# MLA softmax tail reworked: shift rows and sum reciprocals spread by one shared matmul helper, row sums taken after the value products, and an earlier weighing stage

A Trainium2 kernel in Tile, reviewed for correctness before it was run.

## The reference

~~~python
import jax
import jax.numpy as jnp
from jax import lax
import numpy as np
D_MODEL = 1024
BATCH = 1
SEQ = 1024
DEPTH = 1
GRID_W = 64
CTX_LEN = 256
N_HEADS_NA = 8
HEAD_DIM_NA = 64
WIN_H = 8
WIN_W = 16
NA_QCOLS = 16
NA_KCOLS = 32
N_HEADS_MLA = 8
MLA_Q_RANK = 768
MLA_KV_RANK = 256
MLA_NOPE_DIM = 64
MLA_ROPE_DIM = 32
MLA_V_DIM = 64
D_FF = 2816
ROPE_BASE = 10000.0
RMS_EPS = 1e-6
ATTN_QBLOCK = 128
N_MOD = 9
HALF_STEP = 0.5
NA_WIDTH = N_HEADS_NA * HEAD_DIM_NA
MLA_QK_DIM = MLA_NOPE_DIM + MLA_ROPE_DIM
IN_SPLITS = (NA_WIDTH, 2 * NA_WIDTH, 3 * NA_WIDTH, 3 * NA_WIDTH + MLA_Q_RANK,
             3 * NA_WIDTH + MLA_Q_RANK + MLA_KV_RANK,
             3 * NA_WIDTH + MLA_Q_RANK + MLA_KV_RANK + MLA_ROPE_DIM)
IN_COLS = IN_SPLITS[-1] + 2 * D_MODEL
kernel_name = 'hybrid_natten_mla_macaron_block'
def _rmsnorm(x, g):
    x32 = x.astype(jnp.float32)
    y = x32 * lax.rsqrt(jnp.mean(x32 * x32, axis=-1, keepdims=True) + RMS_EPS)
    return y.astype(x.dtype) * g
def _modnorm(x, g_pre, shift, scale):
    return _rmsnorm(x, g_pre) * (1 + scale) + shift
def _residual(x, y, g_post, gate, weight):
    return x + weight * gate * _rmsnorm(y, g_post)
def _swiglu(h, w1, w3, w2):
    return (jax.nn.silu(h @ w1) * (h @ w3)) @ w2
def _axial_angles(n_tokens):
    half = MLA_ROPE_DIM // 4
    freqs = ROPE_BASE ** (-jnp.arange(half, dtype=jnp.float32) / half)
    t = jnp.arange(n_tokens)
    rows = (t // GRID_W).astype(jnp.float32)
    cols = (t % GRID_W).astype(jnp.float32)
    return rows[:, None] * freqs, cols[:, None] * freqs
def _rope_axis(x, ang):
    half = x.shape[-1] // 2
    cos = jnp.cos(ang)[None, :, None, :].astype(x.dtype)
    sin = jnp.sin(ang)[None, :, None, :].astype(x.dtype)
    x1, x2 = x[..., :half], x[..., half:]
    return jnp.concatenate([x1 * cos - x2 * sin, x2 * cos + x1 * sin], axis=-1)
def _axial_rope(x, ang_r, ang_c):
    a = MLA_ROPE_DIM // 2
    return jnp.concatenate([_rope_axis(x[..., :a], ang_r), _rope_axis(x[..., a:], ang_c)], axis=-1)
def _project(h, w_in, b_gate, g_q, g_kv, w_uq, w_ukv):
    B, T, _ = h.shape
    qa, ka, va, cq, ckv, kr, gates = jnp.split(h @ w_in, IN_SPLITS, axis=-1)
    heads = lambda t, n: t.reshape(B, T, n, -1)
    q = heads(_rmsnorm(cq, g_q) @ w_uq, N_HEADS_MLA)
    kv = heads(_rmsnorm(ckv, g_kv) @ w_ukv, N_HEADS_MLA)
    g = jax.nn.sigmoid(gates + b_gate)
    return (heads(qa, N_HEADS_NA), heads(ka, N_HEADS_NA), heads(va, N_HEADS_NA),
            q[..., :MLA_NOPE_DIM], q[..., MLA_NOPE_DIM:],
            kv[..., :MLA_NOPE_DIM], kr[:, :, None, :], kv[..., MLA_NOPE_DIM:],
            g[..., :D_MODEL], g[..., D_MODEL:])
def _mla_q(q_nope, q_rope):
    return jnp.concatenate([q_nope, q_rope], axis=-1)
def _mla_k(k_nope, k_rope):
    k_rope = jnp.broadcast_to(k_rope, k_nope.shape[:-1] + (k_rope.shape[-1],))
    return jnp.concatenate([k_nope, k_rope], axis=-1)
def _attend(q, k, v):
    s = jnp.einsum('bqhd,bkhd->bhqk', q * q.shape[-1] ** -0.5, k).astype(jnp.float32)
    p = jax.nn.softmax(s, axis=-1).astype(v.dtype)
    return jnp.einsum('bhqk,bkhd->bqhd', p, v)
def _blocked_attention(q, k, v):
    B, S, H, dq = q.shape
    qb = q.reshape(B, S // ATTN_QBLOCK, ATTN_QBLOCK, H, dq).swapaxes(0, 1)
    out = lax.map(lambda qq: _attend(qq, k, v), qb)
    return out.swapaxes(0, 1).reshape(B, S, H, v.shape[-1])
def _na_column_tables():
    n_blk = GRID_W // NA_QCOLS
    j = np.arange(n_blk)
    k_start = np.clip(j * NA_QCOLS - WIN_W // 2, 0, GRID_W - NA_KCOLS)
    key_col = k_start[:, None] + np.arange(NA_KCOLS)
    q_col = j[:, None] * NA_QCOLS + np.arange(NA_QCOLS)
    w_start = np.clip(q_col - WIN_W // 2, 0, GRID_W - WIN_W)
    kc = key_col[:, None, :]
    valid = (kc >= w_start[..., None]) & (kc < w_start[..., None] + WIN_W)
    off = np.clip(kc - q_col[..., None], -(WIN_W - 1), WIN_W - 1) + (WIN_W - 1)
    return jnp.asarray(key_col, jnp.int32), jnp.asarray(valid), jnp.asarray(off, jnp.int32)
def _neighbourhood_attention(q, k, v, k_ctx, v_ctx, rpb, n_rows):
    B, S, H, d = q.shape
    kh = min(WIN_H, n_rows)
    n_blk = GRID_W // NA_QCOLS
    n_loc = kh * NA_KCOLS
    key_col, valid, col_off = _na_column_tables()
    grid = lambda t: t.reshape(B, n_rows, GRID_W, H, t.shape[-1])
    qg, kg, vg = grid(q * d ** -0.5), grid(k), grid(v)
    neg = jnp.finfo(jnp.float32).min
    def row(r):
        rs = jnp.clip(r - kh // 2, 0, n_rows - kh)
        q_r = lax.dynamic_index_in_dim(qg, r, axis=1, keepdims=False).reshape(B, n_blk, NA_QCOLS, H, d)
        k_b = jnp.moveaxis(lax.dynamic_slice_in_dim(kg, rs, kh, axis=1)[:, :, key_col], 2, 1)
        v_b = jnp.moveaxis(lax.dynamic_slice_in_dim(vg, rs, kh, axis=1)[:, :, key_col], 2, 1)
        row_off = rs + jnp.arange(kh) - r + (WIN_H - 1)
        bias = rpb[:, row_off[None, None, :, None], col_off[:, :, None, :]]
        s_loc = jnp.einsum('bjqhd,bjakhd->bhjqak', q_r, k_b).astype(jnp.float32) + bias.astype(jnp.float32)
        s_loc = jnp.where(valid[:, :, None, :], s_loc, neg).reshape(B, H, n_blk, NA_QCOLS, n_loc)
        s_ctx = jnp.einsum('bjqhd,bkhd->bhjqk', q_r, k_ctx).astype(jnp.float32)
        p = jax.nn.softmax(jnp.concatenate([s_loc, s_ctx], axis=-1), axis=-1).astype(v.dtype)
        p_loc = p[..., :n_loc].reshape(B, H, n_blk, NA_QCOLS, kh, NA_KCOLS)
        o = (jnp.einsum('bhjqak,bjakhd->bjqhd', p_loc, v_b)
             + jnp.einsum('bhjqk,bkhd->bjqhd', p[..., n_loc:], v_ctx))
        return o.reshape(B, GRID_W, H, v.shape[-1])
    out = lax.map(row, jnp.arange(n_rows))
    return jnp.moveaxis(out, 0, 1).reshape(B, S, H, v.shape[-1])
def _merge(o_na, o_mla, g_na, g_mla, w_o_na, w_o_mla, w_out):
    B, T = o_na.shape[:2]
    y = g_na * (o_na.reshape(B, T, -1) @ w_o_na) + g_mla * (o_mla.reshape(B, T, -1) @ w_o_mla)
    return y @ w_out
def setup_inputs(seed: int = 0) -> dict:
    key = jax.random.key(seed)
    ks = jax.random.split(key, 24)
    nrm = lambda k, shape, s: jax.random.normal(k, shape, jnp.float32) * s
    D = D_MODEL
    return {
        'x': nrm(ks[0], (BATCH, SEQ, D), 1.0),
        'c': nrm(ks[1], (BATCH, D), 1.0),
        'ctx': nrm(ks[2], (BATCH, CTX_LEN, D), 1.0),
        'c_ctx': nrm(ks[3], (D,), 1.0),
        'w_ada': nrm(ks[4], (DEPTH, D, N_MOD * D), 0.5 * D ** -0.5),
        'b_ada': nrm(ks[5], (DEPTH, N_MOD * D), 0.02),
        'norm_g': 1.0 + nrm(ks[6], (DEPTH, 6, D), 0.02),
        'ffn1_w1': nrm(ks[7], (DEPTH, D, D_FF), D ** -0.5),
        'ffn1_w3': nrm(ks[8], (DEPTH, D, D_FF), D ** -0.5),
        'ffn1_w2': nrm(ks[9], (DEPTH, D_FF, D), D_FF ** -0.5),
        'w_in': nrm(ks[10], (DEPTH, D, IN_COLS), D ** -0.5),
        'b_gate': nrm(ks[11], (DEPTH, 2 * D), 0.1),
        'g_q_lora': 1.0 + nrm(ks[12], (DEPTH, MLA_Q_RANK), 0.02),
        'g_kv_lora': 1.0 + nrm(ks[13], (DEPTH, MLA_KV_RANK), 0.02),
        'w_uq': nrm(ks[14], (DEPTH, MLA_Q_RANK, N_HEADS_MLA * MLA_QK_DIM), MLA_Q_RANK ** -0.5),
        'w_ukv': nrm(ks[15], (DEPTH, MLA_KV_RANK, N_HEADS_MLA * (MLA_NOPE_DIM + MLA_V_DIM)), MLA_KV_RANK ** -0.5),
        'rpb': nrm(ks[16], (DEPTH, N_HEADS_NA, 2 * WIN_H - 1, 2 * WIN_W - 1), 0.1),
        'w_o_na': nrm(ks[17], (DEPTH, NA_WIDTH, D), NA_WIDTH ** -0.5),
        'w_o_mla': nrm(ks[18], (DEPTH, N_HEADS_MLA * MLA_V_DIM, D), (N_HEADS_MLA * MLA_V_DIM) ** -0.5),
        'w_out': nrm(ks[19], (DEPTH, D, D), D ** -0.5),
        'ffn2_w1': nrm(ks[20], (DEPTH, D, D_FF), D ** -0.5),
        'ffn2_w3': nrm(ks[21], (DEPTH, D, D_FF), D ** -0.5),
        'ffn2_w2': nrm(ks[22], (DEPTH, D_FF, D), D_FF ** -0.5),
    }
def reference(x, c, ctx, c_ctx, w_ada, b_ada, norm_g, ffn1_w1, ffn1_w3, ffn1_w2, w_in, b_gate,
              g_q_lora, g_kv_lora, w_uq, w_ukv, rpb, w_o_na, w_o_mla, w_out, ffn2_w1, ffn2_w3, ffn2_w2):
    n_lat = x.shape[1]
    n_rows = n_lat // GRID_W
    ang_r, ang_c = _axial_angles(n_lat)
    h_ctx = ctx
    for l in range(DEPTH):
        last = l == DEPTH - 1
        m = jnp.split((jax.nn.silu(c) @ w_ada[l] + b_ada[l])[:, None, :], N_MOD, axis=-1)
        mc = jnp.split(jax.nn.silu(c_ctx) @ w_ada[l] + b_ada[l], N_MOD, axis=-1)
        g = norm_g[l]
        x = _residual(x, _swiglu(_modnorm(x, g[0], m[0], m[1]), ffn1_w1[l], ffn1_w3[l], ffn1_w2[l]),
                      g[1], m[2], HALF_STEP)
        h_ctx = _residual(h_ctx, _swiglu(_modnorm(h_ctx, g[0], mc[0], mc[1]), ffn1_w1[l], ffn1_w3[l], ffn1_w2[l]),
                          g[1], mc[2], HALF_STEP)
        pw = (w_in[l], b_gate[l], g_q_lora[l], g_kv_lora[l], w_uq[l], w_ukv[l])
        qa, ka, va, qn, qr, kn, kr, vb, ga, gb = _project(_modnorm(x, g[2], m[3], m[4]), *pw)
        cqa, cka, cva, cqn, cqr, ckn, ckr, cvb, cga, cgb = _project(_modnorm(h_ctx, g[2], mc[3], mc[4]), *pw)
        o_na = _neighbourhood_attention(qa, ka, va, cka, cva, rpb[l], n_rows)
        k_ctx_mla = _mla_k(ckn, ckr)
        q_mla = _mla_q(qn, _axial_rope(qr, ang_r, ang_c))
        k_mla = jnp.concatenate([k_ctx_mla, _mla_k(kn, _axial_rope(kr, ang_r, ang_c))], axis=1)
        v_mla = jnp.concatenate([cvb, vb], axis=1)
        o_mla = _blocked_attention(q_mla, k_mla, v_mla)
        y = _merge(o_na, o_mla, ga, gb, w_o_na[l], w_o_mla[l], w_out[l])
        x = _residual(x, y, g[3], m[5], 1.0)
        if not last:
            yc = _merge(_attend(cqa, cka, cva), _attend(_mla_q(cqn, cqr), k_ctx_mla, cvb),
                        cga, cgb, w_o_na[l], w_o_mla[l], w_out[l])
            h_ctx = _residual(h_ctx, yc, g[3], mc[5], 1.0)
            h_ctx = _residual(h_ctx, _swiglu(_modnorm(h_ctx, g[4], mc[6], mc[7]), ffn2_w1[l], ffn2_w3[l], ffn2_w2[l]),
                              g[5], mc[8], HALF_STEP)
        x = _residual(x, _swiglu(_modnorm(x, g[4], m[6], m[7]), ffn2_w1[l], ffn2_w3[l], ffn2_w2[l]),
                      g[5], m[8], HALF_STEP)
    return x
_drawn_inputs = setup_inputs
def setup_inputs(seed=0):
    import zlib
    import numpy as np
    out = dict(_drawn_inputs(seed))
    spreads = {}
    factors = {'norm_g': 5.431, 'b_gate': 5.141, 'g_q_lora': 8.0, 'g_kv_lora': 8.0, 'rpb': 8.0}
    for name, (base, spread) in spreads.items():
        noise = np.random.default_rng([zlib.crc32(name.encode()), seed]).standard_normal(out[name].shape)
        drawn = base * np.exp(spread * noise) if base else spread * noise
        out[name] = jnp.asarray(drawn.astype(out[name].dtype))
    for name, factor in factors.items():
        out[name] = (out[name] * factor).astype(out[name].dtype)
    return out
~~~

## The kernel before

This version passed the check below.

Parts that the change does not touch are left out, as marked.

~~~python
from contextlib import ExitStack
from itertools import chain
import concourse.bass as bass
import concourse.tile as tile
from concourse import mybir
from concourse._compat import with_exitstack
F32 = mybir.dt.float32
F32R = mybir.dt.float32r
BF16 = mybir.dt.bfloat16
AF = mybir.ActivationFunctionType
ALU = mybir.AluOpType
AX = mybir.AxisListType
P = 128
D = 1024
DFF = 2816
NF = DFF // P
NLAT = 1024
NCTX = 256
KD = D // P
NH = 8
QR = 768
QK = 96
EPS = 1e-6
MS = QK ** -0.5
GN = 14
TBUFS = 20
LEAD1, LEAD2, PLEAD = 18, 14, 12
NP = NF // 2
NEG = -3.0e38
FMIN = -3.4028235e38
KSTART = (0, 8, 24, 32)
BVAR = (0, 1, 1, 2)
CHUNKS = ((0, 512), (512, 512), (1024, 256))
# ... lines 34 to 36 left out
def hybrid_block(ctx: ExitStack, tc: tile.TileContext, a: dict, out: bass.AP):
    nc = tc.nc
    PSUM = bass.MemoryType.PSUM
    DRAM = bass.MemoryType.DRAM
    cp = ctx.enter_context(tc.tile_pool(name="consts", bufs=1))
    sp = ctx.enter_context(tc.tile_pool(name="stats", bufs=12))
    ps = ctx.enter_context(tc.tile_pool(name="ps", bufs=1, space=PSUM))
    dp = ctx.enter_context(tc.tile_pool(name="scratch", bufs=1, space=DRAM))
# ... lines 45 to 49 left out
    def open_pool(key, name, bufs, side):
        pools[key] = tc.alloc_tile_pool(name=nm(name), bufs=bufs, side=side, reuse_waits="tile")
# ... lines 52 to 54 left out
    def U(dt=F32, key="u"):
        return pools[key].tile([P, 1024], dt, tag="u", name=nm("x" + key))
    def V(dt=F32):
        return U(dt, "v")
    def W(dt=F32R):
        return pools["w"].tile([P, 1024], dt, tag="w", name=nm("w"))
    def T2(dt=F32, n=512):
        return pools["t"].tile([P, n], dt, tag="t", name=nm("t"))
    def X():
        return pools["x"].tile([P, 2560], F32, tag="x", name=nm("xp"))
    def ST(n=1):
        return sp.tile([P, n], F32, tag=f"st{n}", name=nm("st"))
    def DR(shape):
        n = nm("d")
        return dp.tile(shape, F32, tag=n, name=n)
    PBUFS = {"s": 3, "m": 3, "v": 2}
    def PB(tag):
        return ps.tile([P, 512], F32, tag=tag, name=nm("b" + tag), bufs=PBUFS[tag])
# ... lines 73 to 77 left out
    def const(name, shape, src=None, dt=F32):
        t = cp.tile(shape, dt, tag=name, name=name)
# ... lines 80 to 114 left out
    vec, act, pool = Engine(nc.vector), Engine(nc.scalar), Engine(nc.gpsimd)
    def mmul(o, s, m, start, stop):
        return pin(nc.tensor.matmul(o, s, m, start=start, stop=stop, skip_group_check=open_group[0]))
    def turn_(o, x, i):
        return pin(nc.tensor.transpose(o, x, i))
    def mm3(o, s, m, start, stop):
# ... lines 121 to 227 left out
    class AdaHalf:
# ... lines 229 to 237 left out
        def step(self, ks):
            if self.bank is None:
                self.bank = PB("v")
            for k in ks:
                for g in range(4):
                    mmul(self.bank[32 * g:32 * g + 32, :P], sc[:, k, :], self.r[k][:, g * P:(g + 1) * P],
                         start=(k == 0), stop=(k == KD - 1))
        def copy(self):
            self.rows = T2()
            vec.tensor_copy(self.rows[:, :P], self.bank[:, :P])
# ... lines 248 to 608 left out
    class Quarters:
        ORDER = (("a11", "b11"), ("a12", "b21"), ("s1", "t1"), ("s4", "b22"), ("s2", "t2"), ("s3", "t3"), ("a22", "t4"))
        BANKS = (("s", "s", "s", "m"), ("m", "m", "v", "v"))
        LAST = 4
# ... lines 613 to 716 left out
    RAW = 4
# ... lines 718 to 921 left out
    def gate1(v, *x):
        cols[f"g{v}"] = gate_rows(gcol[v], *x)
    o = d1_at + 4 * NP
    plan.spread(ada_steps((4,)), d1_at + 2, d1_at + 5 * NP)
# ... lines 926 to 958 left out
    def chain1(t):
# ... lines 960 to 962 left out
        def get():
            if not made:
                made.extend(residual_steps(ys[t], xin(t), lambda: cols["g0" if t < 8 else "g1"], True, ready[ci], key="u" if t < 4 else "v",
                                           after=(lambda: store(dst, ys[t])) if t < 8 else None))
            return made
# ... lines 968 to 979 left out
    def emit_q(i, ci, x, bank, late=False):
# ... lines 981 to 987 left out
        lv = lo.rearrange("p (j r c) -> p j r c", j=4, r=8)
        act.copy(hv, tv)
        vec.tensor_tensor(lv, tv, f32(hv), op=ALU.subtract)
        for s, x in enumerate((hi, lo)):
# ... lines 992 to 1001 left out
    def emit_cq(i, ci, x, bank):
        t, q = x, T2()
        if bank:
            t = T2()
            act.copy(t, x)
        act.activation(q, t, AF.Square)
        if ci in sq:
# ... lines 1009 to 1044 left out
    def fill0s():
        if not f0s:
            f0s.extend(h2.fill0(ready[0], cols["a1"], mod[3], 0))
        return f0s
    def fill1s():
        if not f1s:
            f1s.extend(h2.fill1(ready[1], cols["a1"], mod[3], 0, k21))
        return f1s
    plan_leads(plan, punits, PLEAD)
# ... lines 1054 to 1072 left out
    def hc2_step(k):
        if k == 0:
            hc2[0] = Rows()
            hsteps.extend(hc2[0].fill(xc2, cols["a1"], mod[3]))
        hsteps[k]()
    def htok(t, k):
# ... lines 1079 to 1084 left out
        return [y[:, (t % 4) * P:(t % 4 + 1) * P] for y in x]
    vws = [DR([NH, P, 256]) for _ in range(4)]
    vcs = DR([NH, P, P])
    cks = DR([NLAT + NCTX, 256])
    class Set:
# ... lines 1090 to 1127 left out
    def va_tile(s, t):
        pb = s.product(t)
        v = U()[:, :512]
        act.copy(v, pb)
        if t < 8:
            for j in range(4):
                for r in range(2):
                    row = 2 * t + r
                    o, q = 64 * r + KSTART[j], (row % 4) * 32
                    g = (row // 4) * 64
                    store(vws[j][:, q:q + 32, g:g + 64].rearrange("h p c -> p h c"),
                          v[o:o + 32, :].rearrange("p (h c) -> p h c", h=NH))
        else:
            g = (t - 8) * 64
            store(vcs[:, :, g:g + 64].rearrange("h p c -> p h c"), v.rearrange("p (h c) -> p h c", h=NH))
    def side_k(s, i):
        pb = PB("m")
# ... lines 1145 to 1169 left out
    def q_stat():
        pb = PB("v")
        for t in range(8):
            mmul(pb[:, t:t + 1], sq[t // 4][:, (t % 4) * P:(t % 4 + 1) * P], ones, True, True)
        ss, r = ST(8), ST(8)
        vec.tensor_copy(ss, pb[:, 0:8])
        pool.tensor_scalar(ss, ss, 1.0 / QR, EPS, op0=ALU.mult, op1=ALU.add)
        pool.tensor_tensor(r, ss, mhalf[:, 0:1].to_broadcast([P, 8]), op=ALU.pow)
        pool.tensor_scalar(ss, r, MS, None, op0=ALU.mult)
        qstat.extend((r, ss))
    plan.spread([q_stat], lat_at + 2, lat_at + 3)
    def rotate(x, cc, ss, nh):
# ... lines 1182 to 1184 left out
        v2 = t2[:, :nh * 32].rearrange("p (h c) -> p h c", h=nh)
        bc = lambda s: s.rearrange("p (o c) -> p o c", o=1).to_broadcast([P, nh, s.shape[-1]])
        vec.tensor_tensor(v1, x, bc(cc), op=ALU.mult)
        for ax in range(2):
# ... lines 1189 to 1217 left out
    def spill(pb, rows, n, dst, c0, scale=1.0):
        hi, lo = T2(F32R), T2(F32R)
        if scale == 1.0:
            act.copy(hi[:rows, :n], pb[:rows, :n])
            vec.tensor_tensor(lo[:rows, :n], pb[:rows, :n], f32(hi[:rows, :n]), op=ALU.subtract)
        else:
# ... lines 1224 to 1240 left out
    def latent_cols(ci, d0, d1, lat, key, cn):
        n = CHUNKS[ci][1]
        for d in range(d0, d1):
# ... lines 1244 to 1247 left out
            for i, t in enumerate(tiles_of(ci)):
                turn_(pb[:, i * P:(i + 1) * P], lat[t][:, (d - d0) * P:(d - d0 + 1) * P], ident)
            hi, lo = [x[:, o:o + n] for x in two]
            act.activation(hi, pb[:, :n], AF.Copy, scale=gqkv[:, d:d + 1])
# ... lines 1252 to 1292 left out
    def q_heads(ci, cn):
        c0 = CHUNKS[ci][0]
        qr = U()
        for i, t in enumerate(tiles_of(ci)):
# ... lines 1297 to 1300 left out
            act.activation(x, pb[:, :256], AF.Copy, scale=qstat[0][:, t:t + 1])
            rotate(x.rearrange("p (h c) -> p h c", h=NH), rope[:, t, 0:32], rope[:, t, 32:64], NH)
            yield
        for i in range(4):
# ... lines 1305 to 1312 left out
            if i in (1, 2):
                pb = PA()
                for j in range(4):
                    turn_(pb[:, j * P:(j + 1) * P], qr[:, j * 256 + (i - 1) * P:j * 256 + i * P], ident)
                spill(pb, P, 512, qrs[i - 1], c0, MS)
            yield
    def kv_heads(ci, cn):
# ... lines 1320 to 1326 left out
        for i, t in enumerate(tiles_of(ci)):
            v = U()[:, :512]
            pb = PA()
            for k in range(2):
                mm3(pb, [x[:, i * P:(i + 1) * P] for x in cn[k]], wukv[k][1], k == 0, k == 1)
            act.copy(v, pb)
            store(vs[t * P:(t + 1) * P, :], v)
            yield
        pb = PA()
        for i, t in enumerate(tiles_of(ci)):
            turn_(pb[:32, i * P:(i + 1) * P], kr[:, t, :], ident)
        spill(pb, 32, n, krs, c0)
    raw = {}
# ... lines 1340 to 1401 left out
    def widen(n):
        x = sums[n // 2].rearrange("p (x o) -> p x o", o=1).to_broadcast([P, 4, 64])
        nc.gpsimd.tensor_copy(wide(n).rearrange("p (x c) -> p x c", x=4), x)
    def sums_of(n):
# ... lines 1406 to 1408 left out
    def heads_out(o, free, b, views, cast=False):
        for s in range(2):
            x = o[s * 64:s * 64 + 64]
            if s * 64 != b:
                x = free[b:b + 64]
                (nc.scalar.copy if cast else nc.gpsimd.tensor_copy)(x, o[s * 64:s * 64 + 64])
            hi, lo, shape = views(s)
            x = shape(x)
            (nc.scalar.copy if cast else nc.gpsimd.tensor_copy)(hi[b:b + 64], x)
            nc.gpsimd.tensor_tensor(lo[b:b + 64], x, f32(hi[b:b + 64]), op=ALU.subtract)
    def weigh(pv, c, vts, pts, start, stop):
        open_group[0] = True
        for e in range(2):
            n = pts[e].shape[-1]
            mmul(pv[64 * e:64 * e + 64, c:c + n], vts[e], pts[e], start, stop)
        open_group[0] = False
    def copy_max(dst, src, m):
        nc.vector.tensor_scalar(dst, src, 1.0, FMIN, op0=ALU.mult, op1=ALU.max, accum_out=m)
    class NaPair:
        def __init__(self):
            self.x, self.pv, self.items = None, [], []
        def weigh(self):
            for x in self.items:
                x.weigh()
        def scores(self, n):
            if n < EARLY:
# ... lines 1435 to 1439 left out
        def bank(self, n):
            if not self.pv or len(self.pv) <= n < EARLY:
                self.pv.append(PB("v"))
            return self.pv[min(n % 2, len(self.pv) - 1)]
        def out(self, n, h, j):
            pv, t = self.pv[0], T2()
            rb, o = t[:, 0:256], t[:, 256:512]
            for i in range(2):
                turn_(pv[:, 256 + i * P:256 + (i + 1) * P], wide(n)[:, i * P:(i + 1) * P], ident)
            nc.scalar.copy(rb, pv[:, 256:512])
            for x in range(len(self.pv)):
                c = slice(x * P, x * P + 256 // len(self.pv))
                nc.vector.tensor_tensor(o[:, c], self.pv[x][:, c], rb[:, c], op=ALU.mult)
            def views(s):
                hi, lo = [x.rearrange("p (s r j c) -> p s j r c", s=2, r=8, j=4)[:, s, j - 1:j + 1, :, :] for x in ona[h // 2]]
                return hi, lo, lambda x: x.rearrange("p (i r c) -> p i r c", i=2, r=8)
            heads_out(o, rb, (h % 2) * 64, views)
    na_pairs = [NaPair() for _ in range(NH * 2)]
    class NaItem:
        def __init__(self, head, j):
            self.head, self.j, self.n = head, j, 4 * head.h + j
            self.jobs, self.begun = [], False
        def scores(self):
            hd, j = self.head, self.j
            cx, loc = [PB("s"), PB("m" if self.n >= EARLY else "v")], [PB("s") for _ in range(2)]
            self.pr = pr = na_pairs[self.n // 2].scores(self.n)
            m, n_, l, r = ST(4), ST(2), ST(2), sums_of(self.n)
            def product(s, far, u):
                rows = slice(64 * s, 64 * s + 64)
                q = hd.q[rows, (u == 1) * 512 + j * P:(u == 1) * 512 + (j + 1) * P]
                k = (hd.kh, hd.kl)[u == 2]
                if far:
                    x, k = cx[s][:, 0:256], k[rows, 768:1024]
                else:
                    x = loc[s][:, :384]
                    k = k[rows, 0:768].rearrange("p (r c) -> p r c", c=64)[:, :, KSTART[j]:KSTART[j] + 32]
                mmul(x, q, k, u == 0, u == 2)
            open_group[0] = True
            for far in (1, 0):
# ... lines 1479 to 1484 left out
            for s in (1, 0):
                nc.vector.tensor_tensor_reduce(out=pr[s][:, :384], in0=loc[s][:, :384],
                                               in1=hd.bias[BVAR[j]][:, s * 384:(s + 1) * 384], scale=1.0, scalar=FMIN,
                                               op0=ALU.add, op1=ALU.max, accum_out=m[:, 2 * s:2 * s + 1])
            nc.vector.tensor_reduce(n_, m.rearrange("p (s c) -> p s c", s=2), axis=AX.X, op=ALU.max, negate=True)
            for s in range(2):
                soft.append(lambda s=s: nc.scalar.activation(pr[s][:, :640], pr[s][:, :640], AF.Exp,
                                                             bias=n_[:, s:s + 1], accum_out=l[:, s:s + 1]))
            def reciprocal():
                nc.vector.reciprocal(r, l)
                if self.n % 2:
                    widen(self.n)
            soft.append(reciprocal)
            yield
        def weigh(self, last=True):
            pv = na_pairs[self.n // 2].bank(self.n)
            for i, (vts, t) in enumerate(self.jobs):
                weigh(pv, (self.n % 2) * P, vts, (t[:, 0:P], t[:, P:2 * P]), not self.begun, last and i == len(self.jobs) - 1)
                self.begun = True
            self.jobs = []
        def values(self):
            hd, j, h, pr = self.head, self.j, self.head.h, self.pr
            vt = lambda g: hd.v[:, j * 256 + g * 64:j * 256 + g * 64 + 64]
            vc = lambda g: hd.bias[1][:, 768 + g * 64:832 + g * 64]
            def turned(blocks, t, eng, tag="m"):
                n = P * len(blocks)
                pb = PB(tag)
                for x, (s, kb) in enumerate(blocks):
                    turn_(pb[:, x * P:(x + 1) * P], pr[s][:, kb * P:(kb + 1) * P], ident)
                (nc.scalar.copy if eng else nc.vector.tensor_copy)(t[:, :n], pb[:, :n])
            def local():
                t = T2()
                turned(((0, 1), (1, 0), (0, 2), (1, 1)), t, 1, "m" if self.n else "v")
                self.jobs += [((vt(1 + e),) * 2, t[:, e * 256:(e + 1) * 256]) for e in range(2)]
            def context():
                t = T2()
                turned(((0, 3), (1, 3), (0, 4), (1, 4)), t, self.n >= 4 * NH - 5, "s" if self.n == 1 else "m")
                self.jobs += [((vc(e),) * 2, t[:, e * 256:(e + 1) * 256]) for e in range(2)]
            def edge():
# ... lines 1524 to 1527 left out
                pair.items.append(self)
                return [pair.weigh, lambda: pair.out(self.n, h, j)] if self.n % 2 else []
            return [local, context, edge]
    class MlaHead:
# ... lines 1532 to 1546 left out
                ld(f32(self.k3[r + 32:r + 64, 0:640]), edge[0:32, 0:640])
            self.keys(1, self.k1, 640, 0, 3)
            self.keys(1, self.k2, 640, 3, 5)
            self.queries(1)
        def second(self):
            h = self.h
            vsv = vs[:, h * 64:(h + 1) * 64].rearrange("(t p) c -> p t c", p=P)
            for t, (x, y, _) in zip(self.value_tiles(), self.VALUES):
                ld(t.rearrange("p (t c) -> p t c", c=64), vsv[:, x:y, :])
        VALUES = ((0, 6, 640), (6, 8, 896), (8, 10, 0))
        def value_tiles(self):
            return [f32(self.k3[:, 640:1024]), f32(self.k2[:, 896:1024]), far[0][:, self.h % 4, :]]
        def value(self, kb):
            for t, (x, y, _) in zip(self.value_tiles(), self.VALUES):
                if kb < y:
                    return t[:, (kb - x) * 64:(kb - x + 1) * 64]
        @staticmethod
        def slots(x):
            return x.rearrange("p (j c) -> p j c", c=P)
        @staticmethod
        def blocks(x, e, lo=0, hi=5):
            return x.rearrange("p (j e c) -> e p j c", e=2, c=P)[e][:, lo:hi, :]
        def queries(self, x):
            h, c0 = self.h, 512 * x
            b, i = (h % 2) * 64, (h % 4) * 32
            qa, qb = self.q[x] = W(), W()
            rope_rows = lambda s: qrs[h // 4][s, i:i + 32, c0:c0 + 512]
            for e in range(2):
                r = 64 * e
                ld(f32(qa[r:r + 64, :]).rearrange("p (s c) -> p s c", s=2),
                   qns[h // 2][:, b:b + 64, c0:c0 + 512].rearrange("s p c -> p s c"))
                ld(f32(qb[r:r + 32, 0:512]), rope_rows(0))
                ld(f32(qb[r + 32:r + 64, 0:512]), rope_rows(1))
            for e in range(2):
                r = 64 * e
                ld(f32(qb[r:r + 32, 512:1024]), rope_rows(0))
                ld(f32(qb[r + 32:r + 64, 512:1024]), edge[1:33, 0:512])
        def keys(self, s, x, o, lo, hi):
            b = (self.h % 2) * 64
            for e in range(2):
                ld(self.slots(f32(x[64 * e:64 * e + 64, o:o + (hi - lo) * P])),
                   self.blocks(kns[self.h // 2][s, b:b + 64, :], e, lo, hi))
        def low_keys(self, r, p):
            return self.k1[r, 640 + p * P:768 + p * P] if p < 3 else self.k2[r, 256 + p * P:384 + p * P]
    far = []
    mla_heads = [MlaHead(h) for h in range(NH)]
    max_bank = ["m"]
    mla_heads = [MlaHead(h) for h in range(NH)]
    class MlaItem:
        def __init__(self, i):
            self.i, self.hd, self.c0 = i, mla_heads[i // 2], (i % 2) * 512
            self.pt, self.pv = [None, None], None
        def maxima(self):
            hd = self.hd
            m = kr.rearrange("p a b -> p (a b)")[:, 16 * (self.i % 4):16 * (self.i % 4) + 16]
            self.m = d = m.rearrange("p (t c) -> p t c", c=4)
            def products(pb, t, x, keys):
                c = slice(t * P, (t + 1) * P)
                qa, qb = hd.q[self.i % 2]
                open_group[0] = True
                for u, (q, k) in enumerate(((qa, hd.k1), (qb, hd.k2))):
                    for e in range(2):
                        r = slice(64 * e, 64 * e + 64)
                        mmul(pb[e][:, x], q[r, c], k[r, keys], u == 0, u == 1)
                open_group[0] = False
            for t in range(4):
                pb = [PB(max_bank[0]) for _ in range(2)]
                products(pb, t, slice(0, 512), slice(0, 512))
                for e in range(2):
                    nc.vector.tensor_reduce(d[:, t, e:e + 1], pb[e], axis=AX.X, op=ALU.max)
                yield
            pb = [PB(max_bank[0]) for _ in range(2)]
            for t in range(4):
                products(pb, t, slice(t * P, (t + 1) * P), slice(512, 640))
            for e in range(2):
                nc.vector.tensor_reduce(d[:, :, 2 + e], pb[e].rearrange("p (t c) -> p t c", t=4), axis=AX.X, op=ALU.max)
            yield
        def shift(self):
            self.n_ = ST(4)
            nc.vector.tensor_reduce(self.n_, self.m, axis=AX.X, op=ALU.max, negate=True)
        def row(self):
            pt = PB("m")
            for t in range(4):
                turn_(pt[0:1, t * P:(t + 1) * P], self.n_[:, t:t + 1], ident)
            for e in range(2):
                nc.scalar.copy(self.hd.q[self.i % 2][1][64 * e + 32:64 * e + 33, 512:1024], pt[0:1, :])
        def scores(self, p):
            hd = self.hd
            qa, qb = hd.q[self.i % 2]
            pb = [PB("s"), PB("v" if (5 * self.i + p) % 2 else "s")]
            lo, hi, k = slice(0, 512), slice(512, 1024), slice(p * P, (p + 1) * P)
            open_group[0] = True
            for u in range(5):
                for e in range(2):
                    r = slice(64 * e, 64 * e + 64)
                    x, y = ((hd.k1[r, k], qa[r, lo]), (hd.k1[r, k], qa[r, hi]), (hd.low_keys(r, p), qa[r, lo]),
                            (hd.k2[r, k], qb[r, lo]), (hd.k3[r, k], qb[r, hi]))[u]
                    mmul(pb[e], x, y, u == 0, u == 4)
            open_group[0] = False
            for e in range(2):
                kb = 2 * p + e
                if kb % 5 == 0:
                    self.pt[kb // 5] = X()
                nc.scalar.activation(self.part(kb), pb[e], AF.Exp)
        def part(self, kb):
            return self.pt[kb // 5][:, (kb % 5) * 512:(kb % 5) * 512 + 512]
        def add(self, kb):
            p, n = self.part(kb), 8 if self.i < 14 else 4
            if kb == 0:
                return
            if kb == 1:
                self.acc = T2()
                nc.gpsimd.tensor_tensor(self.acc, self.part(0), p, op=ALU.add)
            elif kb < n:
                nc.gpsimd.tensor_tensor(self.acc, self.acc, p, op=ALU.add)
            elif kb == n + 1:
                self.l = T2()
                nc.vector.tensor_tensor(self.l, self.part(n), p, op=ALU.add)
            elif kb > n:
                nc.vector.tensor_tensor(self.l, self.l, p, op=ALU.add)
        def total(self):
            nc.vector.tensor_tensor(self.l, self.l, self.acc, op=ALU.add)
        def weigh(self):
            self.pv = pv = PB("v")
            r, t = ST(4), T2()
            self.rb, self.o = t[:, 0:256], t[:, 256:512]
            for x in range(4):
                mmul(pv[:, 256 + x:257 + x], self.l[:, x * P:(x + 1) * P], ones, True, True)
            nc.vector.reciprocal(r, pv[:, 256:260])
            if self.i + 2 < 2 * NH:
                mla[self.i + 2].row()
            for kb in range(10):
                v = self.hd.value(kb)
                x = self.part(kb)
                weigh(pv, 0, (v, v), (x[:, 0:256], x[:, 256:512]), kb == 0, kb == 9)
            for x in range(2):
                weigh(pv, 256 + x * P, [r[:, 2 * e + x:2 * e + x + 1].to_broadcast([P, 64]) for e in range(2)], (ident, ident),
                      True, True)
        def out(self):
            h, pv, rb, o = self.hd.h, self.pv, self.rb, self.o
            nc.scalar.copy(rb, pv[:, 256:512])
            nc.vector.tensor_tensor(o, pv[:, 0:256], rb, op=ALU.mult)
            def views(s):
                hi, lo = [x[:, self.c0 + s * 256:self.c0 + s * 256 + 256] for x in omla[h // 2]]
                return hi, lo, lambda x: x
            heads_out(o, rb, (h % 2) * 64, views, self.i < 14)
    soft, started, todo, pending = [], [], [], []
    AHEAD, LAG, EARLY = 3, 2, 2
    def start(n):
        if n < len(todo):
            it = todo[n]()
            started.append(it)
            yield from it.scores()
    def start_all(n):
        for _ in start(n):
            pass
        while len(soft) > 1:
            soft.pop(0)()
    def na_item(h, j):
        if j == 0 and h:
            for _ in na1 if h == 1 else na_loads(h):
                pass
        return NaItem(heads["na", h], j)
    todo += [lambda h=h, j=j: na_item(h, j) for h in range(NH) for j in range(4)]
    def m_banks():
        banks[0] = "mm"
    plan.spread([m_banks], o + 3, o + 4)
    plan.spread([lambda n=n: start_all(n) for n in range(EARLY)], o + 4, o + 6)
    led_parts = {}
    def first_part(n):
        if n not in led_parts:
            led_parts[n] = list(started[n].values())
        led_parts[n].pop(0)()
    for n in range(EARLY):
        plan.early(lambda n=n: [first_part(n) for _ in range(2)], o + 6 + n)
        plan.spread([lambda n=n: started[n].weigh(False)], o + 6 + n, o + 7 + n)
    plan.spread([weights], o - 1, o)
    plan.spread(calls(na0, 6), o, o + 4)
    plan.spread(calls(na1, 2), o + 5, o + 6)
    plan.run()
    banks[0] = "ms"
    pinned[0] = False
    close_pools("u", "t")
# ... lines 1730 to 1733 left out
    far.append(pools["y"].tile([P, 4, P], F32, tag="y", name=nm("y")))
# ... lines 1735 to 1740 left out
    class FirstMerge:
        PIECES = [(d, ci, k) for d, ci in ((0, 0), (0, 1), (1, 0), (1, 1)) for k in range(4)]
# ... lines 1743 to 1759 left out
    fm = FirstMerge()
    mla = [MlaItem(i) for i in range(2 * NH)]
    tops = chain(*[x.maxima() for x in mla])
    def top(n):
        for _ in range(n):
# ... lines 1765 to 1770 left out
    for n in range(len(todo)):
# ... lines 1772 to 1774 left out
            mla_heads[0].first()
            mla_heads[0].second()
        if n == len(todo) - 3:
            max_bank[0] = "s"
            mla_heads[1].leading()
        ahead = chain(start(EARLY), start(AHEAD)) if n == 0 else start(n + AHEAD) if n + AHEAD < len(todo) else top({len(todo) - 3: 2}.get(n, 1))
        if n + AHEAD < len(todo):
            ahead = chain(ahead, top({len(todo) - 5: 1, len(todo) - 4: 2}.get(n, 0)))
        parts = led_parts[n] if n in led_parts else started[n].values()
        many = len(parts)
        soft_n = list(soft)
        for x, part in enumerate(parts):
            if n == len(todo) - 2 and x == 0:
                mla[0].shift()
            pending.append(part() or [])
            take = -(-len(soft_n) // (many - x))
            for f in soft_n[:take]:
                soft.remove(f)
                f()
            del soft_n[:take]
            if n + AHEAD >= len(todo) or n == 0 and x < 2:
                for _ in range(2):
                    next(ahead, None)
            finish_one()
            if len(pending) > LAG:
                ending += pending.pop(0)
                finish_one()
            if x and n and n + AHEAD < len(todo):
                next(ahead, None)
            if n == len(todo) - 2 and x == 0:
                mla[0].row()
            if n == len(todo) - 2 and x == 2:
                mla_heads[1].first()
        if n == 0:
            next(na1)
        for _ in ahead:
            pass
    max_bank[0] = "m"
    def follow(i, p):
        prev = mla[i - 1] if i else None
        item = mla[i] if i < len(mla) else None
        after = mla[i + 1] if i + 1 < len(mla) else None
        if after and p == (0 if i else 2):
            after.shift()
        if p == 0 and prev:
            prev.add(8)
            prev.add(9)
            prev.total()
            if i % 2 and i // 2 + 2 < NH:
                mla_heads[i // 2 + 2].leading()
        if p == 1 and prev:
            prev.weigh()
            prev.out()
        if p == 3 and i == 0:
            after.row()
        if p == 1 and i % 2 == 0 and i // 2 + 1 < NH:
            mla_heads[i // 2 + 1].first()
            mla_heads[i // 2 + 1].second()
        if item and p:
            for kb in (2 * p - 2, 2 * p - 1):
                item.add(kb)
    UNITS0, UNITS = (2, 2, 1, 1, 1), (1, 1, 1, 1, 1)
    for i, item in enumerate(mla):
        for p in range(5):
            item.scores(p)
            for _ in range((UNITS if i else UNITS0)[p]):
                next(tops, None)
            if i == 0:
                finish_one()
                if pending:
                    ending += pending.pop(0)
                finish_one()
            follow(i, p)
            if i >= 13 and p == 2 and i < 15:
                fm.load(i - 13)
            if i >= 13 and p == 4 and i < 15:
                fm.split()
            if i >= 14 and p in (2, 4):
                fm.step()
                fm.step()
    for p in range(2):
        follow(len(mla), p)
        for _ in range(3):
            if fm.left:
                fm.step()
    while fm.left:
        fm.step()
    pinned[0] = False
    close_pools("y", "x", "t", "w")
    open_pool("t", "half", TBUFS, "left")
    open_pool("u", "units", 24, "left")
    pinned[0] = True
    wos, zt = {}, {}
    gdy = Gated(4)
    y2 = {}
    merge = Quarters(lambda p, x, o: a["wout"][o][p][:, x * 512:(x + 1) * 512], gdy, y2, 4, ((4, 4), (5, 4), (6, 4)),
                     lambda n: "u" if n < 4 or n // 4 in (4, 5) else "v", 1)
    def wo_load(d):
        wos[d] = load(a["wo"][d])
    def wo_split(d, s):
        wos[d, s] = split(wos[d][:, s * 512:(s + 1) * 512])
    def z_load(d):
        for ci in range(2):
            for s in range(2):
                z = zt[d, ci, s] = T2()
                ld(z, zs[8 * s + d][:, ci * 512:(ci + 1) * 512])
    def wo_step(d, ci, s):
        c = slice(ci * 512, ci * 512 + 512)
        if s == 0 and (d, ci) in fm.pb:
            pb = fm.pb[d, ci]
        else:
            pb = PA()
            w = wos[d, s]
            for k in range(4):
                mm3(pb, [x[:, k * P:(k + 1) * P] for x in w], [x[:, c] for x in (ona, omla)[s][k]], k == 0, k == 3)
        z = zt[d, ci, s]
        vec.tensor_tensor(z, pb, z, op=ALU.mult)
        if s:
            x = zt[d, ci, 0]
            vec.tensor_tensor(x, x, z, op=ALU.add)
            gdy.put(d // 2, d % 2, ci, x, False)
    plan = Plan()
    wo_load(0)
    wo_load(1)
    z_load(0)
    wo_split(0, 1)
# ... lines 1901 to 1950 left out
    plan.spread([lead_banks], o, o + 1)
    plan.spread(steps_of(lambda: h3.fill0(ready[0], cols["a2"], mod[6], 0)), o - 3, o + 1)
    plan_leads(plan, units2, LEAD2)
    plan.spread(steps_of(lambda: h3.fill1(ready[1], cols["a2"], mod[6], 0)), o + 8, o + 16)
    e = len(plan.main)
    plan.spread(h3.sums(), o + 16, e)
# ... lines 1957 to 1961 left out
    def last_col():
        cols["g8"] = gate_col(8, 5, 0, 0.5)
    def last_gates():
        cols["g8"] = gate_rows(cols["g8"])
    def done2(t, x):
        y = ys2[t]
        if x == 0:
            cols[t] = U()
            ld(cols[t], x2s[t * P:(t + 1) * P, :])
        elif x == 1:
            r, z = rstd(y, D), U()
            vec.tensor_tensor(z, y, cols["g8"], op=ALU.mult)
            cols[t] = cols[t], r, z
        else:
            xr, r, z = cols[t]
            vec.scalar_tensor_tensor(z, z, r, xr, op0=ALU.mult, op1=ALU.add)
            store(out[t * P:(t + 1) * P, :], z)
    end = {}
    def done_half(t, e):
# ... lines 1981 to 1989 left out
        else:
            vec.tensor_tensor(z[:, o], y[:, o], cols["g8"][:, o], op=ALU.mult)
            r = end[t]["r"] = ST()
            pool.tensor_tensor(r, ss[:, 0:1], ss[:, 1:2], op=ALU.add)
            pool.tensor_tensor(r, r, mhalf[:, 0:1], op=ALU.pow)
            return
        vec.tensor_tensor(z[:, o], y[:, o], cols["g8"][:, o], op=ALU.mult)
    def done_end(t):
        x, z, r = [end[t][n] for n in "xzr"]
# ... lines 1999 to 2020 left out
def _layouts(inputs):
    import numpy as np
    A = np.ascontiguousarray
    g = {k: np.asarray(v) for k, v in inputs.items()}
    cols = lambda v, n: A(np.moveaxis(v.reshape(*v.shape[:-1], n, P), -1, 0))
    d = {}
    d["cT"] = A(np.stack([g["c"].reshape(D), g["c_ctx"].reshape(D)], -1).reshape(KD, P, 2).transpose(1, 0, 2))
    d["ident"] = np.eye(P, dtype=np.float32)
    d["bada"] = cols(g["b_ada"].reshape(9, D), KD)
    d["ng"] = cols(g["norm_g"].reshape(6, D), KD)
    d["gqkv"] = cols(np.concatenate([g["g_q_lora"].reshape(QR), g["g_kv_lora"].reshape(256)]), 8)
    d["bg"] = cols(g["b_gate"].reshape(2 * D), 16)
    d["x"] = A(g["x"].reshape(NLAT, D))
    d["ctx"] = A(g["ctx"].reshape(NCTX, D))
# ... lines 2035 to 2044 left out
    d["wc"] = A(np.stack([kp(w[:, 1536 + 352 * c:1536 + 352 * (c + 1)]) for c in range(3)]))
    parts = lambda w, k, c: A(np.concatenate([y.reshape(k, P, -1) for y in np.split(w.reshape(k, P, NH, -1), [c], -1)], -1))
    d["wuq"] = parts(g["w_uq"], 6, 64)
    d["wukv"] = parts(g["w_ukv"], 2, 64)
# ... lines 2049 to 2059 left out
    d["rope"] = A(rope.reshape(8, P, 64).transpose(1, 0, 2))
    rpb = g["rpb"].reshape(NH, 15 * 31)
    rpb = np.concatenate([rpb, np.full((NH, 1), NEG, np.float32)], 1)
    idx = np.zeros((3, P, 2, 384), np.int64)
    q = np.arange(P)
    kk = np.arange(384)
    for v, j in enumerate((0, 1, 3)):
        for s in range(2):
# ... lines 2068 to 2073 left out
            ok = (kr >= rs) & (kr < rs + 8) & (kc >= ws) & (kc < ws + 16)
            row = np.clip(kr - r + 7, 0, 14)
            idx[v, :, s, :] = np.where(ok, row * 31 + np.clip(kc - qc, -15, 15) + 15, 15 * 31)
    d["bias"] = A(np.take(rpb, idx.reshape(3, P, 768), axis=1))
    return d
def kernel(**inputs):
# ... lines 2080 to 2083 left out
    aps = {k: nc.dram_tensor(f"in_{k}", v.shape, mybir.dt.from_np(v.dtype), kind="ExternalInput").ap()
           for k, v in arrays.items()}
    o = nc.dram_tensor("out_x", (NLAT, D), F32, kind="ExternalOutput").ap()
# ... lines 2087 to 2091 left out
~~~

## The change

The change introduces `rows_of`, which broadcasts four per-token columns along partitions with 64-column matmuls against the identity. It is used for both the softmax shift row and the reciprocal sums. In `MlaItem.weigh` the ten value products now run first, so that the sum over the probability tiles has time to finish on the other engines before the tensor engine needs it; the row sums also become pairs of 64-column matmuls. `finish` gathers the last additions right after the next item's first scores, and the weighing moves from step 1 to step 0 of the next item while `out` stays at step 1.

~~~diff
--- before.py
+++ after.py
@@ -1588,8 +1588,11 @@
                    self.blocks(kns[self.h // 2][s, b:b + 64, :], e, lo, hi))
         def low_keys(self, r, p):
             return self.k1[r, 640 + p * P:768 + p * P] if p < 3 else self.k2[r, 256 + p * P:384 + p * P]
     far = []
+    def rows_of(pb, c, cols):
+        for x in range(2):
+            weigh(pb, c + x * P, [cols[:, 2 * e + x:2 * e + x + 1].to_broadcast([P, 64]) for e in range(2)], (ident, ident), True, True)
     mla_heads = [MlaHead(h) for h in range(NH)]
     max_bank = ["m"]
     mla_heads = [MlaHead(h) for h in range(NH)]
     class MlaItem:
@@ -1625,12 +1628,13 @@
             self.n_ = ST(4)
             nc.vector.tensor_reduce(self.n_, self.m, axis=AX.X, op=ALU.max, negate=True)
         def row(self):
             pt = PB("m")
-            for t in range(4):
-                turn_(pt[0:1, t * P:(t + 1) * P], self.n_[:, t:t + 1], ident)
+            rows_of(pt, 0, self.n_)
             for e in range(2):
-                nc.scalar.copy(self.hd.q[self.i % 2][1][64 * e + 32:64 * e + 33, 512:1024], pt[0:1, :])
+                for x in range(2):
+                    nc.scalar.copy(self.hd.q[self.i % 2][1][64 * e + 32:64 * e + 33, 512 + x * 256:768 + x * 256],
+                                   pt[64 * x:64 * x + 1, 0:256])
         def scores(self, p):
             hd = self.hd
             qa, qb = hd.q[self.i % 2]
             pb = [PB("s"), PB("v" if (5 * self.i + p) % 2 else "s")]
@@ -1663,26 +1667,26 @@
                 self.l = T2()
                 nc.vector.tensor_tensor(self.l, self.part(n), p, op=ALU.add)
             elif kb > n:
                 nc.vector.tensor_tensor(self.l, self.l, p, op=ALU.add)
-        def total(self):
+        def finish(self):
+            self.add(8)
+            self.add(9)
             nc.vector.tensor_tensor(self.l, self.l, self.acc, op=ALU.add)
         def weigh(self):
             self.pv = pv = PB("v")
             r, t = ST(4), T2()
             self.rb, self.o = t[:, 0:256], t[:, 256:512]
-            for x in range(4):
-                mmul(pv[:, 256 + x:257 + x], self.l[:, x * P:(x + 1) * P], ones, True, True)
-            nc.vector.reciprocal(r, pv[:, 256:260])
-            if self.i + 2 < 2 * NH:
-                mla[self.i + 2].row()
             for kb in range(10):
                 v = self.hd.value(kb)
                 x = self.part(kb)
                 weigh(pv, 0, (v, v), (x[:, 0:256], x[:, 256:512]), kb == 0, kb == 9)
-            for x in range(2):
-                weigh(pv, 256 + x * P, [r[:, 2 * e + x:2 * e + x + 1].to_broadcast([P, 64]) for e in range(2)], (ident, ident),
-                      True, True)
+            for x in range(4):
+                weigh(pv, 256 + x, [self.l[:, x * P + 64 * e:x * P + 64 * e + 64] for e in range(2)], (ones, ones), True, True)
+            nc.vector.reciprocal(r, pv[:, 256:260])
+            if self.i + 2 < 2 * NH:
+                mla[self.i + 2].row()
+            rows_of(pv, 256, r)
         def out(self):
             h, pv, rb, o = self.hd.h, self.pv, self.rb, self.o
             nc.scalar.copy(rb, pv[:, 256:512])
             nc.vector.tensor_tensor(o, pv[:, 0:256], rb, op=ALU.mult)
@@ -1816,15 +1820,12 @@
         after = mla[i + 1] if i + 1 < len(mla) else None
         if after and p == (0 if i else 2):
             after.shift()
         if p == 0 and prev:
-            prev.add(8)
-            prev.add(9)
-            prev.total()
             if i % 2 and i // 2 + 2 < NH:
                 mla_heads[i // 2 + 2].leading()
+            prev.weigh()
         if p == 1 and prev:
-            prev.weigh()
             prev.out()
         if p == 3 and i == 0:
             after.row()
         if p == 1 and i % 2 == 0 and i // 2 + 1 < NH:
@@ -1836,8 +1837,10 @@
     UNITS0, UNITS = (2, 2, 1, 1, 1), (1, 1, 1, 1, 1)
     for i, item in enumerate(mla):
         for p in range(5):
             item.scores(p)
+            if i and p == 0:
+                mla[i - 1].finish()
             for _ in range((UNITS if i else UNITS0)[p]):
                 next(tops, None)
             if i == 0:
                 finish_one()
@@ -1851,8 +1854,9 @@
                 fm.split()
             if i >= 14 and p in (2, 4):
                 fm.step()
                 fm.step()
+    mla[-1].finish()
     for p in range(2):
         follow(len(mla), p)
         for _ in range(3):
             if fm.left:
~~~

## The check

The check is the build for the chip, then a run in the instruction-level simulator with its race detector on. The run must end, and the outputs must be finite and agree with the reference within bounds. The ways it can end:

A. it passes
B. a data race: two accesses to the same memory (SBUF, PSUM or DRAM) that nothing orders, a PSUM bank conflict among them
C. a semaphore race: a wait that different increments can meet, or an increment or clear that is not ordered with a wait and can change what the wait sees
D. deadlock or hang: instructions wait on each other for ever, whether the build finds the cycle, the simulator stops, or the run times out
E. NaN or inf turns up in an output or on the way
F. wrong values: finite, but they differ from the reference by more than the check allows
G. a read of memory that was never written or still holds another tile's data, or an access out of bounds
H. the build refuses the kernel: no space, an operand or instruction that the hardware rules do not allow, or a check of the builder such as low-precision accumulation
I. the chip stops the program with an error

## The review, before the run

**Layout of the shift row.** `rows_of(pt, 0, self.n_)` computes `pt[64e+m, 128x+n] = n_[n, 2e+x]`, so partition half e holds token tiles 2e and 2e+1. The copies read `pt[64 * x:64 * x + 1, 0:256]` into columns `512 + x * 256:768 + x * 256`. Tile t = 2x+x' therefore lands at 512 + 128t, as the old transposes placed it. Partitions 0 and 64, columns 0 to 255, are all written before they are read. Both rows 64e+32 get the same values, so any rounding to F32R is common to every key of a query and cancels in the softmax.

**Layout of the sums.** `self.l[:, x * P + 64 * e:x * P + 64 * e + 64]` against `ones` gives `pv[64e+m, 256+x]`, the sum for token 128x+64e+m. That is what the 128-column form gave. `ones` already serves as a one-column moving operand in `q_stat`, so `pts[e].shape[-1]` is 1. All of `pv[:, 256:260]` is written before `reciprocal`. `rows_of(pv, 256, r)` then repeats the old broadcast and fills 256 to 511 on both halves, matching the value halves `x[:, 0:256]` and `x[:, 256:512]`.

**PSUM written bits.** The sums use start=True in the bank that holds the value accumulation. A start clears the bits of the whole bank on the quadrants it writes (the Trainium skill, PSUM page), which would ruin an open group. Here kb runs 0 to 9 and closes before the first sum, and `pin` in `mmul` keeps the tensor engine in code order. Only bits are cleared, so `pv[:, 0:256]` survives for `out`; the old final broadcasts relied on the same fact. The two halves e use different quadrants.

**Order of `n_` and the row.** `follow(i, 0)` calls `after.shift()` before `prev.weigh()`. The weigh of item i-1 calls `mla[i + 2].row()` in its own numbering, which is item i+1, exactly the item just shifted. Item 1 keeps its separate path, with shift at p=2 and row at p=3 of i=0. Item 15 gets its row at i=14, and for item 15 itself the guard stops the call.

**Row against the query loads.** The row overwrites part of `qb`, which `queries` fills. For odd items `queries(1)` comes from `first()`, normally at p=1 two items before the row, so moving the row one step earlier does not pass it. For even items the load is not in the visible lines, but `leading()` for that head runs two items ahead. `maxima` reads only columns 0 to 511 of `qb`, so it does not touch the row.

**Additions.** Each item adds kb 0 to 7 at p=1 to 4, then `finish` adds 8 and 9 and the accumulator. It runs after `scores(0)` of the next item and before `follow(i, 0)`. The last item has its explicit `mla[-1].finish()`. No item is finished twice or left out, and `self.l` exists before each weigh.

**Slots and deadlock.** Tag "v" has two banks. For odd i the order is scores(0), pv, scores(2), scores(4); for even i it is pv, scores(1), scores(3). Each wait is for an earlier exp or for `out`, whose inputs are earlier in the tensor engine's order. Tag "m" has three: two for a maxima step and one for the row, each released by its readers. The T tiles are first written in the same order as before: `l`, then `t` in `out`, then the next `acc`. `first()` still follows the weigh that frees the old key tiles. The last row now precedes the first-merge steps by more than before.

**Hardware rules.** A 64-column FP32 stationary operand at output partition 64, a step-0 stationary operand and an `ident` moving operand were all in use already. The ACT copies move one partition between starts 0/64 and 32/96, which is legal. No bank has an unordered reader; Tile orders `reciprocal` against the later writes to `pv`.

**Least trust.** The sums with start=True now follow the accumulation in one bank, and that rests on the pinned order. `pinned[0] = False` at the end of the section implies that it is on here; the line that sets it is not shown.

Chances: A 0.91, B 0.015, C 0.005, D 0.025, E 0.005, F 0.02, G 0.005, H 0.01, I 0.005.

Forecast: A

## The result

The version passed the check. It also gave the right result on a Trainium2 chip.

## An earlier try

An earlier version of this change was refused by the build:

~~~text
AssertionError: matmul: the stationary operand (lhsT) lowers to [[4, 128], [2, 2], [0, 64]], which must be a [K, M] pattern with exactly one free dimension (got 3 dims including the partition dim); slice or rearrange lhsT so its free dims merge (the compiler back end: "RHS AP can only have one free dimension")
  line 1848, in hybrid_block: follow(i, p)
  line 1824, in follow: prev.weigh()
  line 1686, in weigh: turn_(pv[:, 256 + x * P:256 + (x + 1) * P], halves[:, x, :, :].to_broadcast([P, 2, 64]), ident)
  line 119, in turn_: return pin(nc.tensor.transpose(o, x, i))
~~~

From that version to this one:

~~~diff
--- before.py
+++ after.py
@@ -1583,18 +1583,21 @@
                 ld(f32(qb[r + 32:r + 64, 512:1024]), edge[1:33, 0:512])
         def keys(self, s, x, o, lo, hi):
             b = (self.h % 2) * 64
             for e in range(2):
                 ld(self.slots(f32(x[64 * e:64 * e + 64, o:o + (hi - lo) * P])),
                    self.blocks(kns[self.h // 2][s, b:b + 64, :], e, lo, hi))
         def low_keys(self, r, p):
             return self.k1[r, 640 + p * P:768 + p * P] if p < 3 else self.k2[r, 256 + p * P:384 + p * P]
     far = []
+    def rows_of(pb, c, cols):
+        for x in range(2):
+            weigh(pb, c + x * P, [cols[:, 2 * e + x:2 * e + x + 1].to_broadcast([P, 64]) for e in range(2)], (ident, ident), True, True)
     mla_heads = [MlaHead(h) for h in range(NH)]
     max_bank = ["m"]
     mla_heads = [MlaHead(h) for h in range(NH)]
     class MlaItem:
         def __init__(self, i):
             self.i, self.hd, self.c0 = i, mla_heads[i // 2], (i % 2) * 512
             self.pt, self.pv = [None, None], None
         def maxima(self):
             hd = self.hd
@@ -1620,22 +1623,23 @@
                 products(pb, t, slice(t * P, (t + 1) * P), slice(512, 640))
             for e in range(2):
                 nc.vector.tensor_reduce(d[:, :, 2 + e], pb[e].rearrange("p (t c) -> p t c", t=4), axis=AX.X, op=ALU.max)
             yield
         def shift(self):
             self.n_ = ST(4)
             nc.vector.tensor_reduce(self.n_, self.m, axis=AX.X, op=ALU.max, negate=True)
         def row(self):
             pt = PB("m")
-            for t in range(4):
-                turn_(pt[0:1, t * P:(t + 1) * P], self.n_[:, t:t + 1], ident)
+            rows_of(pt, 0, self.n_)
             for e in range(2):
-                nc.scalar.copy(self.hd.q[self.i % 2][1][64 * e + 32:64 * e + 33, 512:1024], pt[0:1, :])
+                for x in range(2):
+                    nc.scalar.copy(self.hd.q[self.i % 2][1][64 * e + 32:64 * e + 33, 512 + x * 256:768 + x * 256],
+                                   pt[64 * x:64 * x + 1, 0:256])
         def scores(self, p):
             hd = self.hd
             qa, qb = hd.q[self.i % 2]
             pb = [PB("s"), PB("v" if (5 * self.i + p) % 2 else "s")]
             lo, hi, k = slice(0, 512), slice(512, 1024), slice(p * P, (p + 1) * P)
             open_group[0] = True
             for u in range(5):
                 for e in range(2):
                     r = slice(64 * e, 64 * e + 64)
@@ -1671,25 +1675,23 @@
         def weigh(self):
             self.pv = pv = PB("v")
             r, t = ST(4), T2()
             self.rb, self.o = t[:, 0:256], t[:, 256:512]
             for kb in range(10):
                 v = self.hd.value(kb)
                 x = self.part(kb)
                 weigh(pv, 0, (v, v), (x[:, 0:256], x[:, 256:512]), kb == 0, kb == 9)
             for x in range(4):
-                mmul(pv[:, 256 + x:257 + x], self.l[:, x * P:(x + 1) * P], ones, True, True)
+                weigh(pv, 256 + x, [self.l[:, x * P + 64 * e:x * P + 64 * e + 64] for e in range(2)], (ones, ones), True, True)
             nc.vector.reciprocal(r, pv[:, 256:260])
             if self.i + 2 < 2 * NH:
                 mla[self.i + 2].row()
-            halves = r.rearrange("p (e x o) -> p x e o", e=2, x=2)
-            for x in range(2):
-                turn_(pv[:, 256 + x * P:256 + (x + 1) * P], halves[:, x, :, :].to_broadcast([P, 2, 64]), ident)
+            rows_of(pv, 256, r)
         def out(self):
             h, pv, rb, o = self.hd.h, self.pv, self.rb, self.o
             nc.scalar.copy(rb, pv[:, 256:512])
             nc.vector.tensor_tensor(o, pv[:, 0:256], rb, op=ALU.mult)
             def views(s):
                 hi, lo = [x[:, self.c0 + s * 256:self.c0 + s * 256 + 256] for x in omla[h // 2]]
                 return hi, lo, lambda x: x
             heads_out(o, rb, (h % 2) * 64, views, self.i < 14)
     soft, started, todo, pending = [], [], [], []
~~~

## Which parts matter

Each of these was run through the same check:

- the change without its part at lines 1629 to 1632 (from `for t in range(4):`) of the kernel before: passed the check

## Why

**The stationary shape: decided by a run.** The earlier try broadcast both halves of the reciprocals in one stationary operand, `halves[:, x, :, :].to_broadcast([P, 2, 64])`. It lowers to `[[4, 128], [2, 2], [0, 64]]`. The free steps 2 and 0 do not merge into one dimension, and the build refused it. `rows_of` takes one column at a time, `cols[:, 2 * e + x:2 * e + x + 1].to_broadcast([P, 64])`, which leaves one free dimension of step 0. The kernel before already used this form for the reciprocals. The try stopped in the build, so it says nothing about ordering or values.

**The shift row: two forms pass.** `rows_of(pt, 0, self.n_)` puts tiles 0 and 1 on partitions 0 to 63 and tiles 2 and 3 on partitions 64 to 127, in columns 0 to 255 only. The copies read `pt[64 * x:64 * x + 1, 0:256]` into `512 + x * 256:768 + x * 256`, so tile t lands at 512 + 128t. The run that kept the four transposes and the 512-wide copy also passed. The new row code is therefore one of two forms that pass in the new schedule. Mixing them, with the helper and the old `pt[0:1, :]`, would read columns 256 to 511 that this tile never wrote (not run).

**Sums after values in one bank.** The ten products accumulate into `pv[:, 0:256]` from `kb == 0` to `kb == 9`. The sums then start new groups in columns 256 to 259 of the same bank. A start clears written-bits, not data, over the bank's written quadrants (the Trainium skill, PSUM page). With the value group closed, nothing accumulates into it again, and `out` reads intact data. A sum placed between two value steps would make the next product overwrite the partial sum (not run). Two things bear on the order: `mmul` passes through `pin` (its body is not shown), and Tile keeps two matmuls into one bank of one tile in queue order. No run shows which of them is needed.

**Reciprocals against their broadcast.** `nc.vector.reciprocal(r, pv[:, 256:260])` reads the columns that `rows_of(pv, 256, r)` then overwrites. The broadcast also takes `r` as its operand, so it must follow the reciprocal on both counts.

**The earlier weighing step.** In `follow(i, 0)`, `after.shift()` creates `n_` for item i+1 before `prev.weigh()`, whose `mla[self.i + 2].row()` is the row of item i+1. With the two swapped, `row` would use `n_` before it exists (not run). `mla[i - 1].finish()` comes after `scores(0)` and before `follow(i, 0)`, and item 15 has its own `mla[-1].finish()`. Without that last call its weigh would use sums lacking parts 8 and 9 and the accumulator (not run).

**Slots.** Tag "v" has two banks. For odd i, `scores(0)`, `pv`, `scores(2)` and `scores(4)` use it in that order. `scores(4)` may take the slot of `pv`, whose last readers are in `out`, called in `follow(i, 1)` and so earlier in code. For even i above 0, `pv` comes before `scores(1)`, and `scores(3)` may take its slot, again after `out`. The head's `first()` still stands after the `weigh()` that last reads the older head's value tiles.

**Not settled.** Only the row rewrite was removed on its own. The split sums, the new order inside `weigh` and the move to step 0 were never run separately. The body of `leading()` and of `pin` is left out above.

## On a chip

This version also gave the right result on a Trainium2 chip, so the remaining doubt is small. By the Trainium skill's PSUM page, a start that clears another open group's bits gives wrong numbers without an error. The value group must therefore be closed before the sums begin, and the shown results do not state how many inputs or runs the chip comparison covered.

## The review in hindsight

The forecast of A was right. The deciding steps were that kb "runs 0 to 9 and closes before the first sum", that the row lands "as the old transposes placed it", and that `after.shift()` precedes `prev.weigh()`. The run with the old row code agrees with the second. The remark that a step-0 stationary operand was already in use is the point on which the refused earlier try differs: it had a second free dimension.

One small flaw is that the least-trust paragraph says the sums' order "rests on the pinned order". Both groups write the same tile `pv` in one bank, and Tile keeps two such TensorE instructions in queue order, so pinning is not the only support. The phrase "for item 15 itself the guard stops the call" is right; `self.i + 2 < 2 * NH` excludes item 14's weigh as well.

## What to carry to other kernels

When a broadcast becomes a matmul's stationary operand, work out its lowered steps. One step-0 run of 64 columns was accepted here, while two free dimensions with steps 2 and 0 were refused by the build. When a start is moved behind the first product of an accumulation in the same bank and on the same quadrants, check that the accumulation's last product comes first and that nothing adds to it afterwards, because a start clears bits over the whole bank on the quadrants it writes.
